# A change to a kernel

A Trainium2 kernel in Tile for eight cores. Each change is traced through the code before it is run; then its result is given, and at the end why.

## The inputs

From the reference program:

~~~python
D_MODEL = 1024
BATCH = 1
SEQ = 512
DEPTH = 2
HEAD_DIM = 64
MIX_WIDTH = D_MODEL
ATT_Q_HEADS = (MIX_WIDTH // 2) // HEAD_DIM
ATT_KV_HEADS = 2
ATT_GROUP = ATT_Q_HEADS // ATT_KV_HEADS
ATT_WIDTH = ATT_Q_HEADS * HEAD_DIM
ATT_KV_WIDTH = ATT_KV_HEADS * HEAD_DIM
WINDOW = 128
BLOCK = 128
RWKV_HEADS = (MIX_WIDTH // 4) // HEAD_DIM
RWKV_WIDTH = RWKV_HEADS * HEAD_DIM
DECAY_LORA = 64
ICLR_LORA = 64
GATE_LORA = 128
RWKV_GN_EPS = 64e-5
CONV_WIDTH = MIX_WIDTH - ATT_WIDTH - RWKV_WIDTH
CONV_K = 3
ATT_PROJ_WIDTH = ATT_WIDTH + 2 * ATT_KV_WIDTH
RWKV_SIZES = (RWKV_WIDTH, RWKV_WIDTH, RWKV_WIDTH, DECAY_LORA, ICLR_LORA, GATE_LORA)
RWKV_PROJ_WIDTH = 3 * RWKV_WIDTH + DECAY_LORA + ICLR_LORA + GATE_LORA
CONV_PROJ_WIDTH = 3 * CONV_WIDTH
PROJ_WIDTH = ATT_PROJ_WIDTH + RWKV_PROJ_WIDTH + CONV_PROJ_WIDTH
D_FF = 2816
N_MOD = 9
EPS = 1e-6
kernel_name = "hymba_style_hybrid_swa_rwkv7_shortconv_macaron_adaln"
_drawn_inputs = setup_float32
def setup_float32(seed: int = 0) -> dict:
    key = jax.random.key(0)
    ks = iter(jax.random.split(key, 32))
    nrm = lambda shape, s: jax.random.normal(next(ks), shape, jnp.float32) * s
    L, D = DEPTH, D_MODEL
    return {
        'x': nrm((BATCH, SEQ, D), 1.0),
        'c': nrm((BATCH, D), 1.0),
        'w_ada': nrm((L, D, N_MOD * D), 0.1 * D ** -0.5),
        'b_ada': nrm((L, N_MOD * D), 0.01),
        'g_ffn1': 1.0 + nrm((L, D), 0.05),
        'w_ffn1_in': nrm((L, D, 2 * D_FF), D ** -0.5),
        'w_ffn1_out': nrm((L, D_FF, D), D_FF ** -0.5),
        'g_mix': 1.0 + nrm((L, D), 0.05),
        'w_mix_in': nrm((L, D, PROJ_WIDTH), D ** -0.5),
        'w_mix_out': nrm((L, MIX_WIDTH, D), MIX_WIDTH ** -0.5),
        'att_q_gain': 1.0 + nrm((L, HEAD_DIM), 0.05),
        'att_k_gain': 1.0 + nrm((L, HEAD_DIM), 0.05),
        'att_sinks': nrm((L, ATT_Q_HEADS), 1.0),
        'rwkv_mu': jax.random.uniform(next(ks), (L, RWKV_PROJ_WIDTH), jnp.float32),
        'rwkv_w0': jax.random.uniform(next(ks), (L, RWKV_WIDTH), jnp.float32, -6.0, -1.0),
        'rwkv_w_w2': nrm((L, DECAY_LORA, RWKV_WIDTH), 0.1 * DECAY_LORA ** -0.5),
        'rwkv_a0': nrm((L, RWKV_WIDTH), 0.1),
        'rwkv_a_w2': nrm((L, ICLR_LORA, RWKV_WIDTH), 0.1 * ICLR_LORA ** -0.5),
        'rwkv_g_w2': nrm((L, GATE_LORA, RWKV_WIDTH), GATE_LORA ** -0.5),
        'rwkv_k_k': 1.0 + nrm((L, RWKV_WIDTH), 0.1),
        'rwkv_k_a': 1.0 + nrm((L, RWKV_WIDTH), 0.1),
        'rwkv_r_k': nrm((L, RWKV_HEADS, HEAD_DIM), 0.1),
        'rwkv_gn_w': 1.0 + nrm((L, RWKV_WIDTH), 0.05),
        'rwkv_gn_b': nrm((L, RWKV_WIDTH), 0.01),
        'conv_w': nrm((L, CONV_K, CONV_WIDTH), CONV_K ** -0.5),
        'g_ffn2': 1.0 + nrm((L, D), 0.05),
        'w_ffn2_in': nrm((L, D, 2 * D_FF), D ** -0.5),
        'w_ffn2_out': nrm((L, D_FF, D), D_FF ** -0.5),
    }
def setup_float32(seed=0):
    import zlib
    import numpy as np
    out = dict(_drawn_inputs(seed))
    spreads = {}
    factors = {'att_q_gain': 6.777,
     'att_k_gain': 7.327,
     'att_sinks': 12.419,
     'rwkv_w_w2': 8.0,
     'rwkv_a0': 3.526,
     'rwkv_a_w2': 3.645,
     'rwkv_gn_w': 3.338,
     'rwkv_gn_b': 8.0}
    for name, (base, spread) in spreads.items():
        noise = np.random.default_rng([zlib.crc32(name.encode()), seed]).standard_normal(out[name].shape)
        drawn = base * np.exp(spread * noise) if base else spread * noise
        out[name] = __import__('jax').numpy.asarray(drawn.astype(out[name].dtype))
    for name, factor in factors.items():
        out[name] = (out[name] * factor).astype(out[name].dtype)
    return out
def setup_inputs():
    return {k: jnp.asarray(v).astype(jnp.bfloat16) for k, v in setup_float32(0).items()}
~~~

## The kernel

This version passes the check below.

~~~python
from concourse import mybir
import concourse.bass as bass
from concourse.masks import make_identity
BF = mybir.dt.bfloat16
F32 = mybir.dt.float32
FH = mybir.dt.float16
I32 = mybir.dt.int32
ALU = mybir.AluOpType
AF = mybir.ActivationFunctionType
EPS = 1e-6
GN_EPS = 64e-5
NEG = -1e30
E05 = 0.6065306597126334
RSK, RS1, RS0 = 7.091169937227611, -3.334380736793054, 4.997306299611438
NP = 4
TOK = 512 // NP
OWN = TOK // 8
WB = 2
def input_shard_spec():
    return {}
def kernel(tc, ins, outs):
    nc = tc.nc
    V, S, T, Pl = nc.vector, nc.scalar, nc.tensor, nc.gpsimd
    r = nc.sync.partition_id()
    ra = nc.scalar.partition_id()
    head = r // 2
    kvh = r // 4
    oth = r + 1 - 2 * (r % 2)
    ds = bass.ds
    SYNC = mybir.DependencyInfo(mybir.DependencyClass.Sync, mybir.DependencyReason.DATA)
    hist = []
    small = []
    limit = [800000]
    def load(dst, src, nbytes, after=None):
        if not nbytes and after is None:
            nc.scalar.dma_start(dst, src)
            return
        i = nc.sync.dma_start(dst, src)
        for q in small[:2]:
            nc.sync.dma_start(*q)
        del small[:2]
        if after:
            tc.add_manual_dep(i.ins, after.ins.name, SYNC, reason="window")
        tot = 0
        for (j, b) in reversed(hist):
            tot += b
            if tot >= limit[0]:
                tc.add_manual_dep(i.ins, j.ins.name, SYNC, reason="pace")
                break
        hist.append((i, nbytes))
    import contextlib
    st = contextlib.ExitStack()
    with st, tc.block(name="body", schedule_with_timeline_sim=True):
        wp = st.enter_context(tc.sbuf_pool(name="wts", bufs=1))
        wp2 = st.enter_context(tc.sbuf_pool(name="wts2", bufs=2))
        cp = st.enter_context(tc.sbuf_pool(name="consts", bufs=1))
        wk = st.enter_context(tc.sbuf_pool(name="work", bufs=WB))
        ps2 = st.enter_context(tc.psum_pool(name="ps2", bufs=2))
        ps1 = st.enter_context(tc.psum_pool(name="ps1", bufs=1))
        def bank(tag, dt=F32, n=512):
            return (ps1 if tag in ("mm", "at") else ps2).tile([128, n], dt, name=tag)
        def wv(name, l):
            return ins[name][l].rearrange("(kt p) c -> p kt c", p=128)
        fin, fout, wmi, wmo = {}, {}, {}, {}
        def load_ffn_in(l, f, after=None):
            fin[l, f] = wp2.tile([128, 8, 704], BF, name="fin")
            wi = wv(f"w_ffn{f}_in", l)
            for k in range(2):
                for g in range(2):
                    load(fin[l, f][:, 4 * k:4 * k + 4, g * 352:(g + 1) * 352], wi[:, 4 * k:4 * k + 4, ds(r * 352 + g * 2816, 352)], 360448, after)
        def load_ffn_out(l, f, after=None):
            w = ins[f"w_ffn{f}_out"]
            fout[l, f] = wp2.tile([128, 3, 1024], BF, name="fout")
            for a in range(2):
                load(fout[l, f][:, a, :], w[l, ds(r * 352 + 128 * a, 128), :], 262144, after)
            Pl.memset(fout[l, f][0:32, 2, :], 0.0)
            load(fout[l, f][32:128, 2, :], w[l, ds(r * 352 + 256, 96), :], 196608, after)
        def load_mix(l, after=None):
            w = wmi[l] = wp.tile([128, 8, 736], BF, name=f"wmi{l}")
            s = wv("w_mix_in", l)
            def piece(dst, n, off):
                load(w[:, :, dst:dst + n], s[:, :, off if isinstance(off, slice) else ds(off, n)], 2048 * n * (2 if n < 256 else 1), after)
            piece(128, 64, head * 64 + 1024)
            piece(192, 64, head * 64 + 768)
            piece(256, 256, slice(1536, 1792))
            piece(512, 64, kvh * 64 + 640)
            piece(576, 32, r * 32 + 1280)
            piece(608, 32, oth * 32 + 1280)
            piece(0, 64, r * 64)
            piece(64, 64, kvh * 64 + 512)
            piece(640, 32, r * 32 + 1792)
            piece(672, 32, r * 32 + 2048)
            piece(704, 32, r * 32 + 2304)
            o = wmo[l] = wp.tile([128, 1024], BF, name=f"wmo{l}")
            load(o[0:64, :], ins["w_mix_out"][l, ds(r * 64, 64), :], 131072, after)
            load(o[64:96, :], ins["w_mix_out"][l, ds(r * 32 + 512, 32), :], 65536, after)
            load(o[96:128, :], ins["w_mix_out"][l, ds(r * 32 + 768, 32), :], 65536, after)
        vrow1 = cp.tile([128, 128], BF, name="vrow1")
        vrow2 = cp.tile([72, 128], BF, name="vrow2")
        vrow3 = cp.tile([32, 128], BF, name="vrow3")
        Pl.memset(vrow3[:], 0.0)
        kp = lambda ap: ap.rearrange("l (k p) -> (l k) p", p=128)
        warm = cp.tile([128, 1], F32, name="warm")
        V.memset(warm[:], 0.0)
        S.activation(warm[:], warm[:], AF.Tanh)
        crow = cp.tile([8, 128], BF, name="crow")
        nc.sync.dma_start(crow[:], kp(ins["c"][:, :]))
        wada = [wp.tile([128, 8, 1152], BF, name="wada")]
        for k in range(2):
            load(wada[0][:, 4 * k:4 * k + 4, 0:384], wv("w_ada", 0)[:, 4 * k:4 * k + 4, ds(r * 384, 384)], 393216)
        xo = wk.tile([128, 1024], BF, name="ho")
        for p in range(NP):
            load(xo[p * OWN:(p + 1) * OWN, :], ins["x"][0, ds(ra * OWN + p * TOK, OWN), :], 0)
        small.append((vrow1[0:8, :], kp(ins["c"][:, :])))
        small.append((vrow1[8:24, :], kp(ins["g_ffn1"][:, :])))
        small.append((vrow1[56:128, :], kp(ins["b_ada"][0:1, :])))
        small.append((vrow1[24:40, :], kp(ins["g_mix"][:, :])))
        small.append((vrow1[40:56, :], kp(ins["g_ffn2"][:, :])))
        mu = ins["rwkv_mu"]
        small.append((vrow3[0:2, 0:64], mu[:, ds(head * 64 + 256, 64)]))
        small.append((vrow3[0:2, 64:128], mu[:, ds(head * 64, 64)]))
        small.append((vrow3[2:4, :], mu[:, 768:896]))
        small.append((vrow3[4:6, :], mu[:, 896:1024]))
        small.append((vrow3[6:8, 64:96], mu[:, ds(r * 32 + 512, 32)]))
        small.append((vrow3[6:8, 96:128], mu[:, ds(oth * 32 + 512, 32)]))
        small.append((vrow3[8:10, 0:64], ins["rwkv_w0"][:, ds(head * 64, 64)]))
        small.append((vrow3[8:10, 64:128], ins["rwkv_a0"][:, ds(head * 64, 64)]))
        small.append((vrow3[10:12, 0:64], ins["rwkv_k_k"][:, ds(head * 64, 64)]))
        small.append((vrow3[12:14, 0:64], ins["rwkv_k_a"][:, ds(head * 64, 64)]))
        small.append((vrow3[14:16, 0:64], ins["rwkv_r_k"].rearrange("l h d -> l (h d)")[:, ds(head * 64, 64)]))
        small.append((vrow3[16:18, 0:32], ins["rwkv_gn_w"][:, ds(r * 32, 32)]))
        small.append((vrow3[18:20, 0:32], ins["rwkv_gn_b"][:, ds(r * 32, 32)]))
        small.append((vrow3[20:26, 0:32], ins["conv_w"].rearrange("l k c -> (l k) c")[:, ds(r * 32, 32)]))
        small.append((vrow3[26:28, 0:64], ins["att_q_gain"][:, :]))
        small.append((vrow3[28:30, 0:64], ins["att_k_gain"][:, :]))
        sinkb = cp.tile([128, 2], BF, name="sinkb")
        small.append((sinkb[:], ins["att_sinks"][:, ds(r, 1)].rearrange("l o -> o l").to_broadcast([128, 2])))
        w3 = cp.tile([128, 2, 128], BF, name="w3")
        V.memset(w3[:], 0.0)
        small.append((w3[0:64, :, 0:64], ins["rwkv_w_w2"].rearrange("l k c -> k l c")[:, :, ds(head * 64, 64)]))
        small.append((w3[64:128, :, 64:128], ins["rwkv_a_w2"].rearrange("l k c -> k l c")[:, :, ds(head * 64, 64)]))
        wg2 = cp.tile([128, 2, 32], BF, name="wg2")
        small.append((wg2[:], ins["rwkv_g_w2"].rearrange("l k c -> k l c")[:, :, ds(r * 32, 32)]))
        load_ffn_in(0, 1)
        load_ffn_out(0, 1)
        for k in range(4):
            load(wada[0][:, 2 * k:2 * k + 2, 384:1152], wv("w_ada", 0)[:, 2 * k:2 * k + 2, ds(r * 768 + 3072, 768)], 393216)
        load_mix(0)
        def load_later(after):
            load(vrow2[:], kp(ins["b_ada"][1:2, :]), 0, after)
            load_ffn_in(0, 2, after)
            load_ffn_out(0, 2, after)
            wada.append(wp.tile([128, 8, 1152], BF, name="wada"))
            for q in range(4):
                load(wada[1][:, 2 * q:2 * q + 2, :], wv("w_ada", 1)[:, 2 * q:2 * q + 2, ds(r * 1152, 1152)], 589824, after)
            load_ffn_in(1, 1, after)
            load_ffn_out(1, 1, after)
            load_mix(1, after)
        ident = cp.tile([128, 128], BF, name="ident")
        make_identity(nc, ident[:])
        identh = cp.tile([128, 128], FH, name="identh")
        V.tensor_copy(identh[:], ident[:])
        identf = cp.tile([128, 128], F32, name="identf")
        V.tensor_copy(identf[:], ident[:])
        nident = cp.tile([64, 64], BF, name="nident")
        V.tensor_scalar(nident[:], ident[0:64, 0:64], -1.0, None, op0=ALU.mult)
        onesD = cp.tile([128, 128], BF, name="onesD")
        V.memset(onesD[:], 1.0 / 1024.0)
        ones1 = cp.tile([128, 64], BF, name="ones1")
        V.memset(ones1[:], 1.0)
        onesf = cp.tile([128, 128], F32, name="onesf")
        V.memset(onesf[:], 1.0)
        blk2 = cp.tile([128, 2], BF, name="blk2")
        V.memset(blk2[:], 0.0)
        V.memset(blk2[0:64, 0:1], 1.0 / 64.0)
        V.memset(blk2[64:128, 1:2], 1.0 / 64.0)
        zcol = cp.tile([128, 4], F32, name="zcol")
        V.memset(zcol[:], 0.0)
        maskS = cp.tile([128, 256], BF, name="maskS")
        Pl.memset(maskS[:], 0.0)
        Pl.affine_select(out=maskS[:, 0:128], in_=maskS[:, 0:128], pattern=[[1, 128]], compare_op=ALU.is_gt,
                         fill=NEG, base=0, channel_multiplier=-1)
        Pl.affine_select(out=maskS[:, 128:256], in_=maskS[:, 128:256], pattern=[[-1, 128]], compare_op=ALU.is_ge,
                         fill=NEG, base=0, channel_multiplier=1)
        maskA = cp.tile([128, 256], F32, name="maskA")
        Pl.memset(maskA[:, 0:128], -1.0)
        Pl.memset(maskA[:, 128:256], 1.0)
        Pl.affine_select(out=maskA[:, 0:128], in_=maskA[:, 0:128], pattern=[[1, 128]], compare_op=ALU.is_gt,
                         fill=0.0, base=0, channel_multiplier=-1)
        Pl.affine_select(out=maskA[:, 128:256], in_=maskA[:, 128:256], pattern=[[1, 128]], compare_op=ALU.is_ge,
                         fill=0.0, base=0, channel_multiplier=-1)
        Pl.memset(maskA[0:64, 64:128], 0.0)
        Pl.memset(maskA[0:64, 192:256], 0.0)
        scm = cp.tile([64, 256], F32, name="scm")
        V.memset(scm[:], 1.0)
        for q in range(4):
            V.memset(scm[:, 64 * q:64 * q + 1], 0.0)
        bk2 = [cp.tile([128, 2, 2, 128], FH, name=f"bk2_{p}") for p in range(2)]
        for p in range(2):
            Pl.memset(bk2[p][:], 0.0)
        eps65 = cp.tile([64, 2, 4, 65], F32, name="eP65")
        V.memset(eps65[:], 1.0)
        mhalf = cp.tile([128, 1], F32, name="mhalf")
        V.memset(mhalf[:], -0.5)
        def rsqrt(x, shape, nm):
            sl = (slice(0, shape[0]),) + tuple(slice(0, s) for s in shape[1:])
            y = wk.tile([128] + shape[1:], F32, name=f"rsy_{nm}")[sl]
            t = wk.tile([128] + shape[1:], F32, name=f"rst_{nm}")[sl]
            if nm in ('g0', 'g1'):
                Pl.tensor_tensor(y, x, mhalf[sl[0]].to_broadcast(shape), op=ALU.pow)
                return y
            ti = wk.tile([128] + shape[1:], I32, name=f"rsi_{nm}")[sl]
            V.tensor_scalar(ti, x.bitcast(I32), 1, None, op0=ALU.arith_shift_right)
            V.tensor_scalar(y.bitcast(I32), ti, -1.0, 1597463007.0, op0=ALU.mult, op1=ALU.add)
            V.tensor_tensor(t, y, y, op=ALU.mult)
            V.tensor_tensor(t, t, x, op=ALU.mult)
            V.scalar_tensor_tensor(t, t, RS1, t, op0=ALU.add, op1=ALU.mult)
            V.scalar_tensor_tensor(y, t, RS0, y, op0=ALU.add, op1=ALU.mult)
            return y
        cT = cp.tile([128, 8], BF, name="cT")
        cth = cp.tile([128, 8], F32, name="cth")
        pcr = bank("at", BF, 1024)
        T.transpose(pcr[:, 0:8], crow[:], ident[0:8, 0:8])
        ccol = cp.tile([128, 8], F32, name="ccol")
        V.tensor_copy(ccol[:], pcr[:, 0:8])
        S.activation(cth[:], ccol[:], AF.Tanh, scale=0.5)
        V.scalar_tensor_tensor(cth[:], cth[:], 1.0, ccol[:], op0=ALU.add, op1=ALU.mult)
        V.tensor_scalar(cT[:], cth[:], 0.5, None, op0=ALU.mult)
        hres = [cp.tile([128, 8, OWN], F32, name=f"hres{p}") for p in range(NP)]
        px = bank("pj", BF, 1024)
        for kt in range(8):
            T.transpose(px[:, kt * 64:(kt + 1) * 64], xo[0:64, kt * 128:(kt + 1) * 128], ident[0:64, 0:64])
        xT = cp.tile([128, 8, 64], F32, name="xT")
        V.tensor_copy(xT[:].rearrange("p a b -> p (a b)"), px[:, 0:512])
        agb = [cp.tile([128, 8, 8, OWN], FH, name=f"agb{p}") for p in range(NP)]
        rsb = [cp.tile([128, 8, TOK], FH, name=f"rsb{p}") for p in range(NP)]
        snd = [cp.tile([128, 8, 8, OWN], FH, name=f"snd{p}") for p in range(NP)]
        hnb = [cp.tile([128, TOK], FH, name=f"hnb{p}") for p in range(NP)]
        mb = [cp.tile([128, 8, n], F32, name=f"mb{i}") for i, n in enumerate((3, 6, 9))]
        NS = 13 * NP + 3
        cc = st.enter_context(tc.collective(
            replica_groups=[list(range(8))],
            shared_outs=[t[:] for t in (*agb, *rsb, *mb)], sems=NS))
        sems = list(cc.sems)
        def gather(dst, src, pat="R p f -> S p R f"):
            s = sems.pop(0)
            n = cc.remote_dma_broadcast_einops(dst, src, remote_sem=s, repeat=pat)
            cc.wait_inc(s, n, acquire=[dst])
        def a2a(p):
            s = sems.pop(0)
            n = cc.remote_dma_broadcast_einops(rsb[p][:], snd[p][:].rearrange("p s a b -> p s (a b)"), remote_sem=s,
                                               rearrange="R p S f -> S p R f")
            cc.wait_inc(s, n, acquire=[rsb[p][:]])
        def ag(p):
            gather(agb[p][:].rearrange("p r a b -> p r (a b)"), hnb[p][:])
        def mod_part(l, c0, n, i):
            ps = bank("at")
            for j in range(n):
                for k in range(8):
                    T.matmul(ps[:, j:j + 1], wada[l][:, k, c0 + j * 128:c0 + (j + 1) * 128], cT[:, k:k + 1],
                             start=(k == 0), stop=(k == 7))
            ms = cp.tile([128, n], F32, name=f"ms{i}")
            V.tensor_copy(ms[:], ps[:, 0:n])
            gather(mb[i][:], ms[:])
        mods = {}
        def mod_cols(l, kind, m, sc, g):
            o = cp.tile([128, 8], F32, name=f"mod{l}_{m}")
            i, base = (2, 0) if l else ((0, 0) if m < 3 else (1, 24))
            src = mb[i][:].rearrange("p a b -> p (a b)")[:, m * 8 - base:m * 8 - base + 8]
            b = vT1[:, 56 + m * 8:64 + m * 8] if l == 0 else vT2[:, m * 8:m * 8 + 8]
            V.tensor_tensor(o[:], src, b, op=ALU.add)
            if kind == 1:
                V.scalar_tensor_tensor(o[:], o[:], 1.0, g, op0=ALU.add, op1=ALU.mult)
            if kind == 2:
                V.tensor_scalar(o[:], o[:], sc, sc, op0=ALU.mult, op1=ALU.add)
            mods[l, m] = o
        def mod_ready(l, ms):
            for m in ms:
                f = m // 3
                g = vT1[:, 8 + 16 * f + 8 * l:16 + 16 * f + 8 * l]
                mod_cols(l, m % 3, m, 1.0 if f == 1 else 0.25, g)
        def norm(p, l, f):
            G, Sh = mods[l, 3 * f + 1], mods[l, 3 * f]
            h = hres[p]
            sq = wk.tile([128, 8, OWN], BF, name="nsq")
            S.activation(sq[:], h[:], AF.Square)
            hg = wk.tile([128, 8, OWN], F32, name="nhg")
            V.tensor_tensor(hg[:], h[:], G[:].unsqueeze(2).to_broadcast([128, 8, OWN]), op=ALU.mult)
            ps = bank("mm")
            for kt in range(8):
                T.matmul(ps[:, 0:OWN], onesD[:], sq[:, kt, :], start=(kt == 0), stop=(kt == 7))
            x = wk.tile([128, OWN], F32, name="nx")
            V.tensor_scalar(x[:], ps[:, 0:OWN], EPS, RSK, op0=ALU.add, op1=ALU.mult)
            y = rsqrt(x[:], [128, OWN], "n")
            V.tensor_tensor(hg[:], hg[:], y.unsqueeze(1).to_broadcast([128, 8, OWN]), op=ALU.mult)
            V.tensor_tensor(hnb[p][:].rearrange("p (a b) -> p a b", b=OWN), hg[:],
                            Sh[:].unsqueeze(2).to_broadcast([128, 8, OWN]), op=ALU.add)
        def red(p, gate):
            ps = bank("mm")
            for R in range(8):
                T.matmul(ps[:, 0:TOK], ident[:], rsb[p][:, R, :], start=(R == 0), stop=(R == 7))
            t = wk.tile([128, 8, OWN], F32, name="redt")
            V.tensor_tensor(t[:], ps[:, 0:TOK].rearrange("p (a b) -> p a b", b=OWN),
                            gate[:].unsqueeze(2).to_broadcast([128, 8, OWN]), op=ALU.mult)
            V.tensor_tensor(hres[p][:], hres[p][:], t[:], op=ALU.add)
        def out_proj(p, mms, tag, split=False):
            for h in range(2):
                ps = bank(tag)
                for j in range(4):
                    kt = 4 * h + j
                    for i, (w, a) in enumerate(mms):
                        T.matmul(ps[:, j * TOK:(j + 1) * TOK], w[:, kt * 128:(kt + 1) * 128], a, start=(i == 0), stop=(i == len(mms) - 1))
                dst = snd[p][:, :, 4 * h:4 * h + 4, :].rearrange("p s k t -> p k s t")
                src = ps[:].rearrange("p (k s t) -> p k s t", s=8, t=OWN)
                if split and h:
                    V.tensor_copy(dst, src)
                else:
                    S.activation(dst, src, AF.Copy)
            a2a(p)
        def ffn(p, l, f, middle=None):
            wi, wo = fin[l, f], fout[l, f]
            tag = "rw1" if p % 2 and (f, p) != (2, 1) else "pj"
            pgu = [bank(tag), bank(tag)]
            for g in range(2):
                for m in range(3):
                    lo = g * 352 + (m * 128 if m < 2 else 224)
                    for kt in range(8):
                        last = T.matmul(pgu[g][:, m * TOK:(m + 1) * TOK].rearrange("p (s t) -> p s t", t=OWN),
                                        wi[:, kt, lo:lo + 128], agb[p][:, :, kt, :], start=(kt == 0), stop=(kt == 7))
            th = wk.tile([128, 3 * TOK], F32, name="fth")
            act = wk.tile([128, 3 * TOK], FH, name="fact")
            S.activation(th[:], pgu[0][:, 0:3 * TOK], AF.Tanh, scale=0.5)
            V.scalar_tensor_tensor(th[:], th[:], 1.0, pgu[0][:, 0:3 * TOK], op0=ALU.add, op1=ALU.mult)
            V.tensor_tensor(act[:], th[:], pgu[1][:, 0:3 * TOK], op=ALU.mult)
            if middle:
                middle(last)
            out_proj(p, [(wo[:, m, :], act[:, m * TOK:(m + 1) * TOK]) for m in range(3)], "rw0", split=(l == 1 and f == 2 and p == 3))
        carry, outs_mix, mixes, pins = {}, {}, {}, {}
        NOSYNC = mybir.DependencyInfo(mybir.DependencyClass.NoSync, mybir.DependencyReason.DATA)
        def mix(P, l, window=None):
            w = wmi[l]
            rw = f"rw{P}"
            c0 = 256 * P
            blk = lambda t, b: t[:, 128 * b:128 * b + 128]
            def proj(ps, p, lo, n):
                for kt in range(8):
                    o = T.matmul(ps[0:n].rearrange("p (s t) -> p s t", t=OWN), w[:, kt, lo:lo + n],
                                 agb[p][:, :, kt, :], start=(kt == 0), stop=(kt == 7))
                return o
            for b in range(2):
                pA = bank("pj")
                for i in (1, 0, 3, 2):
                    o = proj(pA[:, i * 128:(i + 1) * 128], 2 * P + b, (128, 256, 384, 512)[i], 128)
                S.activation(raw[:, :, 1 + c0 + 128 * b:129 + c0 + 128 * b], pA[:].rearrange("p (a t) -> p a t", t=128), AF.Copy)
            if window:
                window(o)
            m1 = bank("pj")
            m2 = bank("pj")
            for i, d in ((1, m1[:, 256:512]), (0, m1[:, 0:256]), (2, m2[:, 0:256])):
                T.matmul(d, dmu[:, l, i, 0, :], raw[:, i, 1 + c0:257 + c0], start=True, stop=False)
                T.matmul(d, dmu[:, l, i, 1, :], raw[:, i, c0:256 + c0], start=False, stop=True)
            for b in range(2):
                d, t0 = m2[:, 256 + 128 * b:384 + 128 * b], c0 + 128 * b
                T.matmul(d, raw[:, 3, 1 + t0:129 + t0], dmu[:, l, 3, 0, :], start=True, stop=False)
                T.matmul(d, raw[:, 3, t0:128 + t0], dmu[:, l, 3, 1, :], start=False, stop=True)
            P3 = wk.tile([128, 256], FH, name="P3")
            S.activation(P3[0:64, :], m1[0:64, 256:512], AF.Tanh)
            S.activation(P3[64:128, :], m1[64:128, 256:512], AF.Copy)
            kkc = vT3[0:64, 10 + l:11 + l]
            ps3 = bank(rw)
            T.matmul(ps3[:, 0:256], w3[:, l, :], P3[:], start=True, stop=True)
            th3 = wk.tile([128, 256], F32, name="th3")
            S.activation(th3[:], ps3[:, 0:256], AF.Tanh, scale=0.5, bias=hwa[:, l:l + 1])
            P2 = wk.tile([64, 2, 256], FH, name="P2")
            S.activation(P2[:, 0, :], m1[0:64, 0:256], AF.Copy)
            S.activation(P2[:, 1, :], m1[64:128, 0:256], AF.Copy)
            kr_, rr_ = P2[:, 0, :], P2[:, 1, :]
            sqk = wk.tile([64, 256], BF, name="sqk")
            S.activation(sqk[:], kr_, AF.Square, scale=kkc)
            for b in range(2):
                T.matmul(ps3[:, 256 + b:257 + b], blk(sqk, b), ones1[0:64, 0:1], start=True, stop=True)
            lw = wk.tile([64, 256], F32, name="lw")
            V.tensor_scalar(lw[:], th3[0:64, :], -0.5 * E05, -0.5 * E05, op0=ALU.mult, op1=ALU.add)
            cum = wk.tile([64, 256], F32, name="cum")
            V.tensor_tensor_scan(cum[:], scm[:], lw[:], 0.0, ALU.mult, ALU.add)
            ch = lambda t: t.rearrange("p (c t) -> p c t", t=64)
            eP = eps65[:, P]
            iP = wk.tile([64, 256], F32, name="iP")
            S.activation(iP[:], cum[:], AF.Exp, scale=-1.0)
            S.activation(eP[:, :, 1:65], ch(cum[:]), AF.Exp)
            ka = wk.tile([64, 2, 256], FH, name="ka")
            V.tensor_scalar(ka[:, 0, :], th3[64:128, :], hkk[:, l:l + 1], hkk[:, l:l + 1], op0=ALU.mult, op1=ALU.add)
            V.tensor_scalar(ka[:, 1, :], th3[64:128, :], hka[:, l:l + 1], oka[:, l:l + 1], op0=ALU.mult, op1=ALU.add)
            V.tensor_tensor(ka[:], ka[:], kr_.unsqueeze(1).to_broadcast([64, 2, 256]), op=ALU.mult)
            k2 = ka[:, 1, :]
            d2 = wk.tile([128, 2], F32, name="d2")
            V.tensor_scalar(d2[:], ps3[:, 256:258], 1e-24, None, op0=ALU.max)
            V.reciprocal(d2[:], d2[:])
            vtok = wk.tile([128, 2, 128], FH, name="vtok")
            S.activation(vtok[:].rearrange("p b c -> p (b c)"), m2[:, 256:512], AF.Copy)
            P4 = wk.tile([128, 256], FH, name="P4")
            S.activation(P4[:], m2[:, 0:256], AF.Tanh, scale=0.5)
            KR = wk.tile([64, 2, 256], BF, name="KR")
            BbKb = wk.tile([64, 2, 256], BF, name="BbKb")
            V.tensor_tensor(BbKb[:, 0, :], ka[:, 0, :], iP[:], op=ALU.mult)
            V.scalar_tensor_tensor(ch(KR[:, 0, :]), ch(kr_), kkc, eP[:, :, 0:64], op0=ALU.mult, op1=ALU.mult)
            V.tensor_tensor(BbKb[:, 1, :], ka[:, 1, :], iP[:], op=ALU.mult)
            psA = bank(rw)
            for a in range(2):
                for b in range(2):
                    T.matmul(psA[:, (2 * a + b) * 128:(2 * a + b + 1) * 128], blk(BbKb[:, a, :], b), blk(KR[:, 0, :], b),
                             start=True, stop=True)
            MS = wk.tile([128, 2, 2, 128], FH, name="MS")
            for b in range(2):
                V.scalar_tensor_tensor(MS[:, 0, b, :], psA[:, 128 * b:128 * b + 128], d2[:, b:b + 1], maskA[:, 0:128],
                                       op0=ALU.mult, op1=ALU.mult)
            V.tensor_tensor(MS[:, 1], psA[:, 256:512].rearrange("p (b c) -> p b c", c=128),
                            maskA[:, 0:128].unsqueeze(1).to_broadcast([128, 2, 128]), op=ALU.mult)
            V.tensor_tensor(ch(KR[:, 1, :]), ch(rr_), eP[:, :, 1:65], op=ALU.mult)
            rk = wk.tile([64, 256], FH, name="rk")
            Pl.tensor_tensor(rk[:], k2, rr_, op=ALU.mult)
            BK = wk.tile([64, 2, 4, 64], FH, name="BK")
            Pl.tensor_tensor(BK[:], BbKb[:].rearrange("p a (c t) -> p a c t", t=64),
                             eP[:, :, 64:65].unsqueeze(1).to_broadcast([64, 2, 4, 64]), op=ALU.mult)
            dP = wk.tile([64, 4, 64], F32, name="dP")
            pins[l, P] = Pl.tensor_tensor(dP[:], identf[0:64, 0:64].unsqueeze(1).to_broadcast([64, 4, 64]),
                             eP[:, :, 64:65].to_broadcast([64, 4, 64]), op=ALU.mult)
            pC = bank("pj")
            for b in range(2):
                proj(pC[:, 128 * b:128 * b + 128], 2 * P + b, 0, 128)
                o = proj(pC[:, 256 + 128 * b:384 + 128 * b], 2 * P + b, 640, 96)
            qk = wk.tile([128, 256], FH, name="qk")
            S.activation(qk[:], pC[:, 0:256], AF.Copy)
            csb = wk.tile([64, 256], FH, name="csb")
            S.activation(csb[:], pC[0:64, 256:512], AF.Copy)
            V.tensor_tensor(ubuf[:, 2 + c0:258 + c0], csb[32:64, :], pC[64:96, 256:512], op=ALU.mult)
            sqq = wk.tile([128, 256], BF, name="sqq")
            S.activation(sqq[:], qk[:], AF.Square)
            yall = wk.tile([128, 256], FH, name="yall")
            yield o
            kw = dict(skip_group_check=True)
            psm = bank("mm")
            T.matmul(psm[32:64, 256:512], dmu[:, l, 3, 0, 64:96], raw[:, 3, 1 + c0:257 + c0], start=True, stop=False, **kw)
            T.matmul(psm[32:64, 256:512], dmu[:, l, 3, 1, 64:96], raw[:, 3, c0:256 + c0], start=False, stop=True, **kw)
            for k in range(3):
                T.matmul(psm[0:32, 256:512], cwd[:, l, k, :], ubuf[:, c0 + k:c0 + k + 256], start=(k == 0), stop=(k == 2), **kw)
            T.matmul(psm[64:96, 0:256], wg2[:, l, :], P4[:], start=True, stop=True, **kw)
            T.matmul(psm[64:96, 256:512], rkm[:, l, :], rk[:], start=False, stop=True, **kw)
            gsb = wk.tile([32, 256], F32, name="gsb")
            S.activation(gsb[:], psm[64:96, 0:256], AF.Identity, scale=0.5, bias=hg2[:, l:l + 1])
            vf = wk.tile([32, 256], F32, name="vf")
            S.activation(vf[:], psm[32:64, 256:512], AF.Copy)
            bv = wk.tile([32, 256], F32, name="bv")
            V.tensor_tensor(bv[:], psm[64:96, 256:512], vf[:], op=ALU.mult)
            V.tensor_tensor(yall[96:128, :], psm[0:32, 256:512], csb[0:32, :], op=ALU.mult)
            yield o
            ptt = bank(rw, FH, 1024)
            for b in range(2):
                T.transpose(ptt[:, 128 * b:128 * b + 128], MS[:, 0, b, :], identh[:])
            N_ = wk.tile([128, 2, 128], FH, name="NN0")
            S.activation(N_[:].rearrange("p b c -> p (b c)"), ptt[:, 0:256], AF.Copy)
            X = bank(rw)
            for b in range(2):
                T.matmul(X[:, 128 * b:128 * b + 64], blk(KR[:, 0, :], b), nident[:], start=(b == 0), stop=True, skip_group_check=True)
                T.matmul(X[:, 128 * b + 64:128 * b + 128], MS[:, 1, b, :], vtok[:, b, 64:128], start=False, stop=True, skip_group_check=True)
            N0, N1 = [N_[:, b, :] for b in range(2)], [MS[:, 0, b, :] for b in range(2)]
            for j in range(6):
                if j < 5:
                    pN = bank(rw)
                    nn = wk.tile([128, 512], BF, name="NN")
                    for b in range(2):
                        T.matmul(pN[:, 256 + 128 * b:384 + 128 * b], N0[b], N1[b], start=True, stop=True)
                        if j < 4:
                            T.matmul(pN[:, 128 * b:128 * b + 128], N1[b], N0[b], start=True, stop=True)
                    lo_ = 0 if j < 4 else 256
                    S.activation(nn[:, lo_:512], pN[:, lo_:512], AF.Copy)
                xs = wk.tile([128, 256], BF, name="xs")
                V.tensor_copy(xs[:], X[:, 0:256])
                for b in range(2):
                    T.matmul(X[:, 128 * b:128 * b + 128], N1[b], blk(xs, b), start=False, stop=True, skip_group_check=True)
                N0, N1 = [blk(nn, b) for b in range(2)], [nn[:, 256 + 128 * b:384 + 128 * b] for b in range(2)]
            GH = wk.tile([128, 2, 128], FH, name="GH")
            for b in range(2):
                S.activation(GH[:, b, :], X[:, 128 * b:128 * b + 128], AF.Copy, scale=d2[:, b:b + 1])
            yield o
            pqk = bank("at")
            for b in range(2):
                T.matmul(pqk[:, 2 * b:2 * b + 2], blk(sqq, b), blk2[:], start=True, stop=True)
            stt = wk.tile([128, 4], F32, name="stt")
            V.tensor_scalar(stt[:], pqk[:, 0:4], EPS, RSK, op0=ALU.add, op1=ALU.mult)
            rs = rsqrt(stt[:], [128, 4], "s")
            rq8 = wk.tile([128, 4], F32, name="rq8")
            V.tensor_scalar(rq8[:], rs, 0.125, None, op0=ALU.mult)
            for b in range(2):
                dk = wk.tile([128, 128], FH, name="dk")
                V.tensor_scalar(dk[:], identh[:], rs[:, 2 * b + 1:2 * b + 2], None, op0=ALU.mult)
                T.matmul(pqk[64:128, 128 * b + 128:128 * b + 256], qkgB[:, l, :], dk[:], start=True, stop=True)
            kn = wk.tile([64, 256], FH, name="kn")
            V.tensor_tensor(kn[:], qk[64:128, :], pqk[64:128, 128:384], op=ALU.mult)
            psR = bank("at")
            for b in range(2):
                for a in range(2):
                    T.matmul(psR[:, (2 * a + b) * 128:(2 * a + b + 1) * 128], blk(BbKb[:, a, :], b), blk(KR[:, 1, :], b),
                             start=True, stop=True)
            MR = wk.tile([128, 2, 2, 128], FH, name="MR")
            V.tensor_tensor(MR[:].rearrange("p a b c -> p (a b) c"), psR[:].rearrange("p (a c) -> p a c", c=128),
                            maskA[:, 128:256].unsqueeze(1).to_broadcast([128, 4, 128]), op=ALU.mult)
            sc = bank("at")
            knp = [carry.get("kn"), kn[:, 0:128]]
            vtp = [carry.get("vtok"), vtok[:, 0, 0:64]]
            lo = [0 if P else 128, 0]
            for b in range(2):
                q, o_ = qk[0:64, 128 * b:128 * b + 128], 256 * b
                T.matmul(sc[:, o_ + lo[b]:o_ + 256], ident[:], maskS[:, lo[b]:256], start=True, stop=False)
                if lo[b] == 0:
                    T.matmul(sc[:, o_:o_ + 128], q, knp[b], start=False, stop=False)
                T.matmul(sc[:, o_ + 128:o_ + 256], q, kn[:, 128 * b:128 * b + 128], start=False, stop=True)
            nm = wk.tile([128, 2], F32, name="nm")
            if P:
                V.tensor_reduce(nm[:], sc[:].rearrange("p (b c) -> p b c", c=256), axis=mybir.AxisListType.X, op=ALU.max)
            else:
                for b in range(2):
                    V.tensor_reduce(nm[:, b:b + 1], sc[:, 256 * b + lo[b]:256 * b + 256], axis=mybir.AxisListType.X, op=ALU.max)
            V.tensor_tensor(nm[:], nm[:], rq8[:].rearrange("p (b j) -> p b j", j=2)[:, :, 0], op=ALU.mult)
            V.tensor_scalar(nm[:], nm[:], sinkf[:, l:l + 1], -1.0, op0=ALU.max, op1=ALU.mult)
            pr = wk.tile([128, 512], FH, name="pr")
            den = wk.tile([128, 2], F32, name="den")
            for b in range(2):
                sl = slice(256 * b + lo[b], 256 * b + 256)
                S.activation(pr[:, sl], sc[:, sl], AF.Exp, bias=nm[:, b:b + 1], scale=rq8[:, 2 * b:2 * b + 1], accum_out=den[:, b:b + 1])
            es = wk.tile([128, 2], F32, name="es")
            S.activation(es[:], nm[:], AF.Exp, bias=sinkf[:, l:l + 1])
            V.tensor_tensor(den[:], den[:], es[:], op=ALU.add)
            V.reciprocal(den[:], den[:])
            pTp = bank("at")
            for b in range(2):
                dn = wk.tile([128, 128], FH, name="dn")
                V.tensor_scalar(dn[:], identh[:], den[:, b:b + 1], None, op0=ALU.mult)
                for j in range(lo[b] // 128, 2):
                    c = 256 * b + 128 * j
                    T.matmul(pTp[:, c:c + 128], pr[:, c:c + 128], dn[:], start=True, stop=True)
            pT = wk.tile([128, 512], FH, name="pT")
            S.activation(pT[:, lo[0]:512], pTp[:, lo[0]:512], AF.Copy)
            psO = bank("at")
            kw = dict(skip_group_check=True)
            for b in range(2):
                o_ = psO[0:64, 128 * b:128 * b + 128]
                if lo[b] == 0:
                    T.matmul(o_, vtp[b], pT[:, 256 * b:256 * b + 128], start=True, stop=False)
                T.matmul(o_, vtok[:, b, 0:64], pT[:, 256 * b + 128:256 * b + 256], start=(lo[b] > 0), stop=True)
            S.activation(yall[0:64, :], psO[0:64, 0:256], AF.Copy)
            carry["kn"], carry["vtok"] = kn[:, 128:256], vtok[:, 1, 0:64]
            yield o
            pbk = bank(rw, FH, 1024)
            for b in range(2):
                for a in range(2):
                    T.transpose(pbk[:, 128 * b + 64 * a:128 * b + 64 * a + 64],
                                BK[:, a, 2 * b:2 * b + 2, :].rearrange("p c t -> p (c t)"), identh[0:64, 0:64])
            pbv = pbk[:, 0:256].rearrange("p (b k) -> p b k", k=128)
            S.activation(bk2[P][0:64, :, 0, :], pbv[0:64], AF.Copy)
            S.activation(bk2[P][64:128, :, 1, :], pbv[64:128], AF.Copy)
            yn = wk.tile([128, 2, 32], FH, name="yn")
            mv = wk.tile([128, 2, 2], F32, name="mv")
            xv = wk.tile([128, 2], F32, name="xv")
            Ys, ETs, Qps = [], [], []
            M = carry.get("M") if P else None
            for b in range(2):
                ps = bank(rw)
                Y, psE, psQ = ps[:, 0:64], ps[0:64, 64:192], ps[0:64, 192:320]
                psS = ps[0:64, 320:448]
                G_, H_ = GH[:, b, 0:64], GH[:, b, 64:128]
                vr, bk = vtok[:, b, 64:128], bk2[P][:, b]
                ncs = 1 if (P == 1 and b == 1) else 2
                T.matmul(Y, MR[:, 0, b, :], H_, start=True, stop=False, **kw)
                T.matmul(psE.rearrange("p (c k) -> p c k", k=64), G_, bk[:, :, 0:64], start=False, stop=True, **kw)
                T.matmul(psQ, G_, MR[:, 0, b, :], start=False, stop=True, **kw)
                for c in range(ncs):
                    o_ = psS[:, 64 * c:64 * c + 64]
                    T.matmul(o_, bk[:, c, 0:64], H_, start=False, stop=False, **kw)
                    T.matmul(o_, bk[:, c, 64:128], vr, start=False, stop=True, **kw)
                T.matmul(Y, MR[:, 1, b, :], vr, start=False, stop=True, **kw)
                ET = wk.tile([64, 2, 64], FH, name="ET")
                V.tensor_tensor(ET[:], psE.rearrange("p (c k) -> p c k", k=64), dP[:, 2 * b:2 * b + 2, :], op=ALU.add)
                Qp = wk.tile([64, 128], FH, name="Qp")
                V.tensor_tensor(Qp[:], psQ, blk(KR[:, 1, :], b), op=ALU.add)
                Ys.append((ps, psS, ncs))
                ETs.append(ET)
                Qps.append(Qp)
            for b in range(2):
                ps, psS, ncs = Ys[b]
                Ms = []
                for c in range(2):
                    Ms.append(M)
                    if c >= ncs:
                        break
                    o_ = psS[:, 64 * c:64 * c + 64]
                    if M is not None:
                        T.matmul(o_, ETs[b][:, c, :], M[:], start=False, stop=True, **kw)
                    M = wk.tile([64, 64], FH, name=f"M{2 * b + c}")
                    V.tensor_copy(M[:], o_)
                for c in range(2):
                    if Ms[c] is not None:
                        T.matmul(ps[64 * c:64 * c + 64, 0:64], Qps[b][:, 64 * c:64 * c + 64], Ms[c][:], start=False, stop=True, **kw)
                bst = wk.tile([128, 6], F32, name="bst")
                V.bn_stats(bst[:], ps[:, 0:64])
                V.bn_aggr(mv[:, b, :], bst[:])
            carry["M"] = M
            V.tensor_scalar(xv[:], mv[:, :, 1], GN_EPS, None, op0=ALU.add)
            rg = rsqrt(xv[:], [128, 2], f"g{P}")
            for b in range(2):
                V.tensor_scalar(yn[:, b, :], Ys[b][0][:, 0:32], mv[:, b, 0:1], rg[:, b:b + 1], op0=ALU.subtract, op1=ALU.mult)
            psT = bank(rw, FH, 1024)
            for b in range(2):
                T.transpose(psT[0:32, 128 * b:128 * b + 128], yn[:, b, :], identh[:])
            y1 = wk.tile([32, 256], F32, name="y1")
            V.scalar_tensor_tensor(y1[:], psT[0:32, 0:256], vT3[0:32, 16 + l:17 + l], bv[:], op0=ALU.mult, op1=ALU.add)
            V.scalar_tensor_tensor(yall[64:96, :], y1[:], vT3[0:32, 18 + l:19 + l], gsb[:], op0=ALU.add, op1=ALU.mult)
            for b in range(2):
                outs_mix[l, 2 * P + b] = (wmo[l][:], blk(yall, b))
            yield o
        mod_part(0, 0, 3, 0)
        sq0 = cp.tile([128, 8, 64], BF, name="sq0")
        S.activation(sq0[:].rearrange("p a b -> p (a b)"), px[:, 0:512], AF.Square)
        ps = bank("mm")
        for kt in range(8):
            T.matmul(ps[:, 0:64], onesD[:], sq0[:, kt, :], start=(kt == 0), stop=(kt == 7))
        x0 = cp.tile([128, 64], F32, name="x0")
        V.tensor_scalar(x0[:], ps[:, 0:64], EPS, RSK, op0=ALU.add, op1=ALU.mult)
        y0 = rsqrt(x0[:], [128, 64], "0")
        vT1 = cp.tile([128, 128], F32, name="vT1")
        pt = bank("at", BF, 1024)
        T.transpose(pt[:, 0:128], vrow1[:], ident[:])
        V.tensor_copy(vT1[:], pt[:, 0:128])
        mod_ready(0, (0, 1, 2))
        G0, S0 = mods[0, 1], mods[0, 0]
        hg0 = cp.tile([128, 8, 64], F32, name="hg0")
        V.tensor_tensor(hg0[:], xT[:], G0[:].unsqueeze(2).to_broadcast([128, 8, 64]), op=ALU.mult)
        for p in range(NP):
            sl = slice(p * OWN, (p + 1) * OWN)
            V.tensor_tensor(hg0[:, :, sl], hg0[:, :, sl], y0[:, sl].unsqueeze(1).to_broadcast([128, 8, OWN]), op=ALU.mult)
            V.tensor_tensor(hnb[p][:].rearrange("p (a b) -> p a b", b=OWN), hg0[:, :, sl],
                            S0[:].unsqueeze(2).to_broadcast([128, 8, OWN]), op=ALU.add)
            ag(p)
        for p in range(NP):
            Pl.tensor_copy(hres[p][:], xT[:, :, p * OWN:(p + 1) * OWN])
        vT3 = cp.tile([128, 32], F32, name="vT3")
        omu = cp.tile([128, 8], F32, name="omu")
        hwa = cp.tile([128, 2], F32, name="hwa")
        hka = cp.tile([64, 2], F32, name="hka")
        hkk = cp.tile([64, 2], F32, name="hkk")
        oka = cp.tile([64, 2], F32, name="oka")
        qkg = cp.tile([64, 2], F32, name="qkg")
        rkm = cp.tile([64, 2, 32], FH, name="rkm")
        sinkf = cp.tile([128, 2], F32, name="sinkf")
        def small_consts():
            pt3 = bank("at", BF, 1024)
            T.transpose(pt3[:, 0:32], vrow3[:], ident[0:32, 0:32])
            V.tensor_copy(vT3[:], pt3[:, 0:32])
            V.tensor_scalar(omu[:], vT3[:, 0:8], -1.0, 1.0, op0=ALU.mult, op1=ALU.add)
            V.tensor_scalar(hwa[:], vT3[:, 8:10], 0.5, None, op0=ALU.mult)
            V.tensor_scalar(hkk[:], vT3[0:64, 10:12], 0.5, None, op0=ALU.mult)
            V.tensor_scalar(hka[:], vT3[0:64, 12:14], 0.5, None, op0=ALU.mult)
            V.tensor_scalar(oka[:], vT3[0:64, 12:14], -0.5, 1.0, op0=ALU.mult, op1=ALU.add)
            V.tensor_tensor(qkg[:], vT3[0:64, 26:28], vT3[0:64, 28:30], op=ALU.mult)
            V.tensor_tensor(rkm[:], onesf[0:64, 0:64].rearrange("p (l c) -> p l c", c=32), vT3[0:64, 14:16].unsqueeze(2).to_broadcast([64, 2, 32]), op=ALU.mult)
            tc.keep_in_program_order(V.tensor_copy(sinkf[:], sinkb[:]))
        dmu = cp.tile([128, 2, 4, 2, 128], FH, name="dmu")
        cwd = cp.tile([32, 2, 3, 32], FH, name="cwd")
        qkgB = cp.tile([128, 2, 64], FH, name="qkgB")
        hg2 = cp.tile([32, 2], F32, name="hg2")
        raw = cp.tile([128, 4, 513], FH, name="raw")
        Pl.memset(raw[:, :, 0:1], 0.0)
        ubuf = cp.tile([32, 514], FH, name="ubuf")
        Pl.memset(ubuf[:, 0:2], 0.0)
        def mix_consts(l):
            for i in range(4):
                S.activation(dmu[:, l, i, 0, :], identh[:], AF.Copy, scale=omu[:, 2 * i + l:2 * i + l + 1])
                S.activation(dmu[:, l, i, 1, :], identh[:], AF.Copy, scale=vT3[:, 2 * i + l:2 * i + l + 1])
            for k in range(3):
                V.tensor_scalar(cwd[:, l, k, :], identh[0:32, 0:32], vT3[0:32, 20 + 3 * l + k:21 + 3 * l + k], None, op0=ALU.mult)
            dq = cp.tile([64, 64], F32, name=f"dq{l}")
            V.tensor_scalar(dq[:], identf[0:64, 0:64], qkg[:, l:l + 1], None, op0=ALU.mult)
            pk = bank("at")
            T.matmul(pk[:, 0:64], onesf[0:64, :], dq[:], start=True, stop=True)
            T.matmul(pk[0:32, 64:65], wg2[:, l, :], ones1[:, 0:1], start=True, stop=True)
            V.tensor_copy(qkgB[:, l, :], pk[:, 0:64])
            V.tensor_scalar(hg2[:, l:l + 1], pk[0:32, 64:65], 0.5, None, op0=ALU.mult)
        vT2 = cp.tile([128, 72], F32, name="vT2")
        stages = []
        for l in range(2):
            for f in range(3):
                stages.append((l, f))
        def reduce_next(i, p):
            l, f = stages[i]
            red(p, mods[l, 3 * f + 2])
            if i < 5:
                norm(p, *stages[i + 1])
                return
            V.tensor_copy(hnb[p][:].bitcast(BF), hres[p][:].rearrange("p a b -> p (a b)"))
        def gather_next(i, p):
            if i < 5:
                ag(p)
                return
            hb, ab = hnb[p][:].bitcast(BF), agb[p][:].bitcast(BF)
            gather(ab, hb.rearrange("p (k t) -> p k t", t=OWN), "R p k t -> S p k R t")
        def finish(p):
            ab = agb[p][:].bitcast(BF)
            po = bank(f"rw{p % 2}", BF, 1024)
            for kt in range(8):
                T.transpose(po[:, kt * 128:(kt + 1) * 128], ab[:, kt, :, :].rearrange("p r t -> p (r t)"), ident[:])
            ho = wk.tile([128, 1024], BF, name="ho")
            V.tensor_copy(ho[:, 0:512], po[:, 0:512])
            S.activation(ho[:, 512:1024], po[:, 512:1024], AF.Copy)
            nc.sync.dma_start(outs[0][0, p * TOK:(p + 1) * TOK, :], ho[:])
        def rest_of_mods(last):
            with tc.issue_after(last.ins):
                mod_part(0, 384, 6, 1)
                mod_ready(0, range(3, 9))
        def mix_setup(last):
            with tc.issue_after(last.ins):
                small_consts()
                mix_consts(0)
        def both(last):
            rest_of_mods(last)
            mix_setup(last)
        def mods1(last):
            with tc.issue_after(last.ins):
                pt2 = bank("at", BF, 1024)
                T.transpose(pt2[:, 0:72], vrow2[:], ident[0:72, 0:72])
                V.tensor_copy(vT2[:], pt2[:, 0:72])
                mod_part(1, 0, 9, 2)
                mod_ready(1, range(9))
        def window1(o):
            load_ffn_in(1, 2, o)
            load_ffn_out(1, 2, o)
        middle = {(0, 1): both, (2, 0): lambda o: mix_consts(1)}
        prog = "C00 C01 R00 C02 R01 C03 R02 R03 C10 D10 D10 D10 D10 O10 O11 M00 C12 D12 D12 D12 D12 R10 R11 O12 O13 R12 R13  C20 C21 R20 C22 R21 C23 R22 C30 R23 C31 R30 C32 R31 C33 R32 R33 C40 D40 D40 D40 D40 O40 O41 C42 D42 D42 D42 D42 R40 R41 O42 O43 R42 R43  C50 C51 R50 C52 R51 C53 R52 F50 F51 R53 F52 F53"
        for ev in prog.split():
            i, p = int(ev[1]), int(ev[2])
            l, f = stages[i]
            if ev[0] == "O":
                out_proj(p, [outs_mix[l, p]], f"rw{p // 2}")
                if p == 0 and (l, 1) in pins:
                    tc.add_manual_dep(cc.last_trigger.ins, pins[l, 1].ins.name, NOSYNC, reason="queue")
            elif ev[0] == "F":
                finish(p)
            elif ev[0] in "RN":
                with tc.high_priority() if f != 1 else contextlib.nullcontext():
                    reduce_next(i, p)
                if ev[0] == "R":
                    gather_next(i, p)
            elif ev[0] == "G":
                gather_next(i, p)
            elif ev[0] == "D":
                next(mixes[i, p])
            elif ev[0] == "M":
                mods1(o)
            elif f == 1:
                steps = mix(p // 2, l, None if p else (load_later, window1)[l])
                o = next(steps)
                mixes[i, p] = steps
            else:
                ffn(p, l, 1 if f == 0 else 2, middle.get((i, p)))
~~~

## The check

Each version is built for the chip and then run in the instruction-level simulator with its race detector on. The run must end, and the outputs must be finite and agree with the reference within bounds. A version can fail by a data race, a semaphore race, a deadlock, NaN or inf, wrong values, a read of memory that it has not written, or a refusal by the build. The simulator fills memory that was never written with NaN and refuses most reads of bytes that still belong to an earlier tile. Tile gives a tile its slot at its first write; tiles of one tag take their slots in the order in which the code first writes them, while other ready work may be reordered; a deadlock over slots is found when the kernel is built.

## Change 1, to the kernel above

~~~diff
--- before.py
+++ after.py
@@ -105,12 +105,13 @@
         S.activation(warm[:], warm[:], AF.Tanh)
         crow = cp.tile([8, 128], BF, name="crow")
         nc.sync.dma_start(crow[:], kp(ins["c"][:, :]))
+        xo = wk.tile([128, 1024], BF, name="ho")
+        for p in range(NP):
+            e, c = (nc.sync, r) if p < 2 else (nc.scalar, ra)
+            e.dma_start(xo[p * OWN:(p + 1) * OWN, :], ins["x"][0, ds(c * OWN + p * TOK, OWN), :])
         wada = [wp.tile([128, 8, 1152], BF, name="wada")]
         for k in range(2):
             load(wada[0][:, 4 * k:4 * k + 4, 0:384], wv("w_ada", 0)[:, 4 * k:4 * k + 4, ds(r * 384, 384)], 393216)
-        xo = wk.tile([128, 1024], BF, name="ho")
-        for p in range(NP):
-            load(xo[p * OWN:(p + 1) * OWN, :], ins["x"][0, ds(ra * OWN + p * TOK, OWN), :], 0)
         small.append((vrow1[0:8, :], kp(ins["c"][:, :])))
         small.append((vrow1[8:24, :], kp(ins["g_ffn1"][:, :])))
         small.append((vrow1[56:128, :], kp(ins["b_ada"][0:1, :])))
~~~

### Trace

1. The diff has one hunk in two places.
 - Added: `xo = wk.tile([128, 1024], BF, name="ho")` moves above the `wada` allocation, followed by four direct DMAs. For p = 0, 1 they go on `nc.sync` with index `r`; for p = 2, 3 on `nc.scalar` with index `ra`.
 - Removed: the same tile and four `load(..., 0)` calls after the two `wada[0]` loads. Touched: pool `wk`, tag "ho", SBUF rows 0..63 of `xo`, DRAM `ins["x"]`, the SP and ACT queues.

2. Are the four old loads equivalent to the new ones, side effects included? In `load`, `if not nbytes and after is None:` leads to `nc.scalar.dma_start(dst, src)` and `return`. With nbytes 0 and no `after`, the old calls neither appended to `hist` nor drained `small`. The new direct calls do neither as well. So `hist` still starts with the two 393216-byte `wada` loads.

3. Does pacing or the draining of `small` shift? The two `wada` loads run while `small` is still `[]` in both versions: its first append, `small.append((vrow1[0:8, :], ...))`, stands after both places. The first `load_ffn_in(0, 1)` piece then drains two entries as before. The number of paced loads is unchanged, so every small DMA is still issued. Closed by `del small[:2]` being reached the same number of times.

4. Are the addresses right? OWN = 512/4/8 = 16 and TOK = 128.
 - p = 0: `xo[0:16]` from x rows r*16 .. r*16+15, on sync.
 - p = 1: `xo[16:32]` from r*16+128, on sync.
 - p = 2: `xo[32:48]` from ra*16+256, on scalar.
 - p = 3: `xo[48:64]` from ra*16+384. For core 7 the last row is 7*16+384+15 = 511, within SEQ 512.
 The rows match the old form, provided `r` and `ra` both hold the core number.

5. Is each register read on its own engine? `r = nc.sync.partition_id()` belongs to sync, and sync DMAs already use it, as in `ds(r * 384, 384)`. `ra = nc.scalar.partition_id()` belongs to scalar. The pair `(nc.sync, r) if p < 2 else (nc.scalar, ra)` keeps engine and register together. The local name `c` is a loop variable in `kernel`. Does anything later read `c` expecting another value? Inside `mix`, `for c in range(ncs)` and `c = 256 * b + 128 * j` bind their own local; `ins["c"]` is a string key. `e` is not read elsewhere either. No capture.

6. Does the move upset the slots of "ho"? The tag has `bufs=WB` = 2. `xo` is first written by these DMAs, and the other "ho" tiles come in `finish(p)`, four of them at the end: `ho` for p = 0 takes the second slot, p = 1 reuses the slot of `xo` after its readers, the `px` transposes. That order is unchanged. `xo` still precedes all of them, so no cycle of slots arises. `wada` is in pool `wp`, a different pool, with bufs=1 and two tiles of one tag; its order is also unchanged.

7. Can the DMA be read early? The transposes read `xo[0:64, ...]`, written by four DMAs on two queues. The Trainium skill's DMA page says a completion semaphore is what orders such reads, and that issue order on a queue does not. Tile tracks read-after-write dependencies per tile and generates the waits, so PE waits for both queues' DMAs. The four writes cover disjoint partitions 0-15, 16-31, 32-47, 48-63: no write overlap. Rows 64..127 stay unwritten, and `T.transpose(px[...], xo[0:64, ...], ident[0:64, 0:64])` reads only 0..63.

8. Is a new operand illegal? Plain bf16 to bf16 copies of 16 partitions by 2 KiB rows are neither casts nor transposes, and the skill lists simple loads for SP and ACT. 16 rows each is far below 65,535 descriptors per engine. Starting partition 16 is a DMA matter, not a compute operand.

9. Could scalar be held up, or scalar's earlier work deadlock? Before it on ACT stands `S.activation(warm[:], warm[:], AF.Tanh)`, which waits only on the `warm` memset. The sync queue holds `crow` and then the two `xo` loads; none waits on a later instruction. The paced waits in `load` point to earlier DMAs only. No cycle closes.

10. SBUF space: no tile was added or resized. Total unchanged.

11. Weighing: the change moves four loads earlier and splits them over two queues. The riskiest access is the PE read of `xo` rows filled from two queues; Tile's tracked dependency from `xo[p * OWN:(p + 1) * OWN, :]` to the transposes covers it. No fault was found, so the forecast is a pass.

Verdict before the run: it passes the check (chance of passing: 96 in 100).

### Result

The version passed the check.

## Why change 1 passed

A near version read memory that it had not written, or went out of bounds:

~~~text
concourse.bass_interp.WorkerFailure: Worker process crashed during simulation: 1 (exit code 1), 4 (exit code 1), 5 (exit code 1), 7 (exit code 1), 8 (exit code 1)
Worker 1 raised ValueError: ho_129: access pattern [[16384, 4], [1, 16384]] at element offset 0, with 2-byte elements, spans bytes [0, 32768) of each partition, counted from the tensor's first byte there, but the tensor's bytes there are [0, 2048). On trn2 a run past the end does not wrap into the next partition: it lands on whatever is allocated after the tensor in the same one. Keep the access inside the tensor, or allocate one tensor that covers the whole range
[cut]
~~~

From that version to this one:

~~~diff
--- before.py
+++ after.py
@@ -106,9 +106,11 @@
         crow = cp.tile([8, 128], BF, name="crow")
         nc.sync.dma_start(crow[:], kp(ins["c"][:, :]))
+        xo = wk.tile([128, 1024], BF, name="ho")
+        for p in range(NP):
+            e, c = (nc.sync, r) if p < 2 else (nc.scalar, ra)
+            e.dma_start(xo[p * OWN:(p + 1) * OWN, :], ins["x"][0, ds(c * OWN + p * TOK, OWN), :])
         wada = [wp.tile([128, 8, 1152], BF, name="wada")]
         for k in range(2):
             load(wada[0][:, 4 * k:4 * k + 4, 0:384], wv("w_ada", 0)[:, 4 * k:4 * k + 4, ds(r * 384, 384)], 393216)
-        xo = wk.tile([128, 1024], BF, name="ho")
-        load(xo[0:64, :].rearrange("(p t) d -> p t d", p=NP), ins["x"][0].rearrange("(p q) d -> p q d", p=NP)[:, ds(ra * OWN, OWN), :], 0)
         small.append((vrow1[0:8, :], kp(ins["c"][:, :])))
         small.append((vrow1[8:24, :], kp(ins["g_ffn1"][:, :])))
~~~

Four loads fill rows 0 to 63 of `xo`, whose row is 1024 bf16 elements, 2048 bytes per partition. The place where this could break is how the 64 rows are named in the SBUF operand. `xo[p * OWN:(p + 1) * OWN, :]` is a plain slice: 16 partitions from p*16 through dim 0, 1024 elements within each row. The four slices tile 0-63 exactly, and the transposes read only `xo[0:64, ...]`.

The near version used one DMA with `xo[0:64, :].rearrange("(p t) d -> p t d", p=NP)`. Its dim 0 steps 16 rows, 16*1024 = 16384 elements, with count 4; `t` and `d` merge into a run of 16*1024 = 16384 elements. That is the message's `[[16384, 4], [1, 16384]]`: 32768 bytes in a partition of a tensor holding 2048. The Trainium skill's SBUF and DMA pages give the same rule: partitions come from dim 0 alone, and later steps run on within the same partition, past the end of the tensor's row if they are too long. Message and page agree.

The other risk, two queues feeding one tile, is covered by the dependencies tracked on `xo` and by pairing `nc.sync` with `r` and `nc.scalar` with `ra`. Pacing is untouched, since the old call with 0 bytes returned before `hist` and `small`.

On a chip. No chip run of this version is shown, and a pass in the simulator leaves that open.

The trace in hindsight. The forecast was right. Step 4 (rows and destinations, ending at 7*16+384+15 = 511) and step 8 (plain row copies) decided it, with step 2 showing that the removed calls left no side effect.

Step 5 is false where it says "The local name `c` is a loop variable in `kernel`": the loop variable is `p`, and `c` is set by tuple assignment inside that loop. Its conclusion, that nothing later reads this `c`, holds.

The trace never named the partition rule that the near version broke, although its plain slices satisfy it. The pass settles the doubts over registers, slots and queues as far as the check goes; it shows nothing about speed.

To carry over. When the loads of an SBUF tile are merged or split, write out each SBUF-side pattern and check that partitions move only through dim 0 and that every later run fits within the tile's row.
